# A change to a kernel

A Trainium2 kernel in raw Bass for eight cores. Each change is traced through the code before it is run; then its result is given, and at the end why.

## The inputs

From the reference program:

~~~python
D_MODEL = 1024
BATCH = 1
SEQ = 1024
DEPTH = 1
DEC_BATCH = 8
DEC_SEQ = 1
PAST_LEN = 1024
PAGE_SIZE = 128
HEAD_DIM = 64
W_MIX = D_MODEL
W_SB = W_MIX // 2
W_FOX = W_MIX - W_SB
H_SB = W_SB // HEAD_DIM
H_FOX = W_FOX // HEAD_DIM
N_HEADS = H_SB + H_FOX
D_FF = 4 * D_MODEL
N_META = 16
Q_BLOCK = 128
N_IN = 3 * W_SB + 3 * W_FOX + H_FOX
EPS = 1e-6
NEG = -1e30
FORGET_BIAS_INIT = 2.0
kernel_name = "hymba_stickbreaking_fox_decode_step"
_drawn_inputs = setup_inputs
def setup_inputs(seed: int = 0) -> dict:
    key = jax.random.key(seed)
    ks = jax.random.split(key, 24)
    n_pages = PAST_LEN // PAGE_SIZE
    n_used = DEC_BATCH * n_pages
    n_pool = n_used + (n_used + 3) // 4
    nrm = lambda k, shape, s=1.0: jax.random.normal(k, shape, jnp.float32) * s
    gain = lambda k, shape: 1.0 + nrm(k, shape, 0.05)
    page_table = jax.random.permutation(ks[5], n_pool)[:n_used].reshape(DEC_BATCH, n_pages).astype(jnp.int32)
    return {
        "x_prompt": nrm(ks[0], (BATCH, SEQ, D_MODEL)),
        "x_sample": nrm(ks[1], (DEC_BATCH, DEC_SEQ, D_MODEL)),
        "cache_k": nrm(ks[2], (DEPTH, n_pool, PAGE_SIZE, N_HEADS, HEAD_DIM)),
        "cache_v": nrm(ks[3], (DEPTH, n_pool, PAGE_SIZE, N_HEADS, HEAD_DIM)),
        "cache_logf": jax.nn.log_sigmoid(FORGET_BIAS_INIT + nrm(ks[4], (DEPTH, n_pool, PAGE_SIZE, H_FOX))),
        "page_table": page_table,
        "meta_tokens": nrm(ks[6], (N_META, D_MODEL)),
        "norm_attn": gain(ks[7], (DEPTH, D_MODEL)),
        "w_in": nrm(ks[8], (DEPTH, D_MODEL, N_IN), D_MODEL ** -0.5),
        "b_forget": FORGET_BIAS_INIT + nrm(ks[9], (DEPTH, H_FOX), 0.5),
        "q_norm": gain(ks[10], (DEPTH, HEAD_DIM)),
        "k_norm": gain(ks[11], (DEPTH, HEAD_DIM)),
        "out_norm_sb": gain(ks[12], (DEPTH, W_SB)),
        "out_norm_fox": gain(ks[13], (DEPTH, W_FOX)),
        "w_out": nrm(ks[14], (DEPTH, W_MIX, D_MODEL), W_MIX ** -0.5),
        "norm_mlp": gain(ks[15], (DEPTH, D_MODEL)),
        "w_up": nrm(ks[16], (DEPTH, D_MODEL, D_FF), D_MODEL ** -0.5),
        "w_down": nrm(ks[17], (DEPTH, D_FF, D_MODEL), D_FF ** -0.5),
    }
def setup_inputs(seed=0):
    import zlib
    import numpy as np
    out = dict(_drawn_inputs(seed))
    spreads = {}
    factors = {}
    for name, (base, spread) in spreads.items():
        noise = np.random.default_rng([zlib.crc32(name.encode()), seed]).standard_normal(out[name].shape)
        drawn = base * np.exp(spread * noise) if base else spread * noise
        out[name] = __import__('jax').numpy.asarray(drawn.astype(out[name].dtype))
    for name, factor in factors.items():
        out[name] = (out[name] * factor).astype(out[name].dtype)
    return out
~~~

## The kernel

This version passes the check below. Parts that the changes do not touch are left out, as marked.

~~~python
from contextlib import ExitStack
import numpy as np
import concourse.bass as bass
import concourse.mybir as mybir
from concourse.alu_op_type import AluOpType as ALU
F32 = mybir.dt.float32
F32R = mybir.dt.float32r
BF16 = mybir.dt.bfloat16
I32 = mybir.dt.int32
ACT = mybir.ActivationFunctionType
AX = mybir.AxisListType
CORES = 8
P = 128
D = 1024
KT = D // P
SEQ, META = 1024, 16
TP = META + SEQ
SAMPLE = TP
T = TP + 2
OWN = SEQ // CORES
NQ = OWN + 1
HD = 64
NH, H_FOX = 16, 8
PAIRS = NH // 2
SB_PAIRS = PAIRS // 2
GROUPS = 4
GW = D // GROUPS
NBLK = 9
PAGES, PAGE = 8, 128
# ... lines 30 to 35 left out
CHUNKS = [(0, 348), (348, 696), (696, T)]
ROWS = [(0, 512), (512, 1024), (1024, TP)]
RAW = 4
# ... lines 39 to 49 stand in the diff
def key_jobs(p):
    return [("K", p, ci) for ci in range(len(CHUNKS))]
# ... lines 52 to 57 left out
FILL = {
# ... lines 59 to 77 left out
JOBS = [(n, job) for n in sorted(FILL) for job in FILL[n]]
JOB = {job: i for i, (_, job) in enumerate(JOBS)}
BY_ACT = ("own_sum", "V", "q_sum", "N", "spread", "o_sum")
# ... lines 81 to 105 stand in the diff
    if item[0] == "V":
        return JOB[("V", item[1] - 1, NBLK - 1)] + 1 if item[1] else 0
    return JOB[("K", item[1] - 1, len(CHUNKS) - 1)] + 1 if item[1] else 0
UNITS = [(which, half, page) for half in range(2) for which in "kv" for page in range(PAGES)]
# ... lines 110 to 124 left out
        slot, count = unit_arrived(("v", half, page))
# ... lines 126 to 135 left out
def f(ap):
    return ap.bitcast(F32)
def flat(ap):
    return ap.rearrange("p a b -> p (a b)")
class Memory:
    def __init__(self, nc, stack):
        self.nc, self.stack = nc, stack
    def buf(self, name, *shape, dtype=F32):
        return self.stack.enter_context(self.nc.sbuf_tensor("sb_" + name, [P, *shape], dtype))
    def sem(self, name):
        return self.stack.enter_context(self.nc.semaphore(name))
    def sems(self, name, n):
        return [self.sem(f"{name}{i}") for i in range(n)]
def decoder(nc, d):
    with ExitStack() as keep:
        m = Memory(nc, keep)
        ps = keep.enter_context(nc.psum_tensor("ps", [P, 8, 512], F32))
        b = dict(
# ... lines 154 to 160 stand in the diff
            tokens = Memory(nc, st)
            b |= dict(h_hi=tokens.buf("h_hi", KT, T, dtype=F32R), h_lo=tokens.buf("h_lo", KT, T, dtype=F32R))
        b["late"] = m.buf("late", 2 * KT * T)
        with ExitStack() as st:
            attention_phase(nc, d, b, s, Memory(nc, st))
        with ExitStack() as st:
# ... lines 167 to 173 stand in the diff
        a=m.buf("a", T), w=m.buf("w", 2, T), turned=m.buf("turned", NBLK, P), q=m.buf("q", PAIRS, NQ),
# ... lines 175 to 182 stand in the diff
        part=m.buf("part", 1), rows_f=m.buf("rows_f", 3, PAGES), rows=m.buf("rows", 3, PAGES, dtype=I32),
        lfp=m.buf("lfp", PAGES, H_FOX), mx=m.buf("mx", 2), nmx=m.buf("nmx", 2), den=m.buf("den", 2), rden=m.buf("rden", 2),
        dec_s=m.buf("dec_s", 2, PAGES, H_FOX), dec_sp=m.buf("dec_sp", PAGES, H_FOX), dec_t=m.buf("dec_t", PAGES, H_FOX),
# ... lines 186 to 196 stand in the diff
    constants(nc, d, b, s)
    with nc.Block() as block:
        heads_sync(block, d, b, s)
        heads_pool(block, d, b, s)
        heads_scalar(block, b, s)
        heads_vector(block, b, s)
# ... lines 203 to 232 stand in the diff
            sp.dma_start(b["own_col"][:, :], d["own_col"]).then_inc(s["loads"], 16)
        @block.gpsimd
        def _(pool):
# ... lines 236 to 246 left out
        def _(act):
            act.preload_act_table_set("natural_log_exp_and_others")
        @block.tensor
        def _(pe):
# ... lines 251 to 253 left out
        def _(dve):
            dve.memset(b["ones"][:, :], 1.0).then_inc(s["ones"], 1)
            dve.memset(b["negones"][:, :], -1.0)
# ... lines 257 to 263 stand in the diff
            dve.memset(b["blockones"][0:HD, 0:HD], 1.0)
            dve.memset(b["blockones"][HD:P, HD:P], 1.0)
            dve.wait_ge(s["built"], 4)
            dve.tensor_copy(b["part"][:, :], b["part_i"][:, 0:1]).then_inc(s["copied"], 1)
            dve.tensor_copy(b["identb"][:, :], b["ident"][:, :])
            dve.tensor_copy(b["sel"][0:H_FOX, :], b["ident"][0:H_FOX, 0:H_FOX])
            dve.tensor_copy(b["sel"][32:32 + H_FOX, :], b["ident"][32:32 + H_FOX, 32:32 + H_FOX])
# ... lines 271 to 284 stand in the diff
                sp.wait_ge(s["job"], JOB[("O", 2 * before[1] + 1)] + 1)
# ... lines 286 to 293 stand in the diff
                    load_late(sp, d, b, s, late)
# ... lines 295 to 300 left out
    sp.dma_start(late_tile(b, i), d["w_late"][N_OUT + i]).then_inc(s["late_in"][i % LATE], 16)
def heads_pool(block, d, b, s):
    @block.gpsimd
    def _(pool):
# ... lines 305 to 324 left out
        def values_out(g):
            pool.wait_ge(s["act_empty"], emptied(("V", g, NBLK - 1)))
# ... lines 327 to 345 stand in the diff
        for page in range(PAGES):
# ... lines 347 to 349 left out
        pool.wait_ge(s["gate"], 1)
# ... lines 351 to 378 left out
        pool.wait_ge(s["nl_out"], 16)
# ... lines 380 to 402 stand in the diff
            act.wait_ge(s["job"], i + 1)
            kind = job[0]
            if kind == "own_sum":
                act.activation(b["rown"][:, :], bank[:, 0:NQ], ACT.Ln, scale=1.0 / D, bias=eps[:, :]
                               ).then_inc(s["act_empty"], 1)
                act.wait_ge(s["act_empty"], emptied(job))
                act.activation(b["rown"][:, :], b["rown"][:, :], ACT.Exp, scale=-0.5).then_inc(s["rown"], 1)
            elif kind == "V":
                _, g, blk = job
                rows = P if blk < NBLK - 1 else T - SEQ
# ... lines 413 to 418 stand in the diff
                act.activation(flat(b["q_sq"][:, :, :]), bank[:, 0:2 * NQ], ACT.Ln, scale=1.0 / HD, bias=eps[:, :]
                               ).then_inc(s["act_empty"], 1)
            elif kind == "N":
                t0, t1 = CHUNKS[job[2]]
                act.activation(b["norm"][:, t0:t1], bank[:, 0:t1 - t0], ACT.Ln, scale=1.0 / HD, bias=eps[:, :]
                               ).then_inc(s["act_empty"], 1)
            elif kind == "o_sum":
                act.activation(b["o_root"][:, :], bank[:, 0:NQ], ACT.Ln, scale=2.0 / D, bias=eps[:, :]
                               ).then_inc(s["act_empty"], 1)
                act.wait_ge(s["act_empty"], emptied(job))
                act.activation(b["o_root"][:, :], b["o_root"][:, :], ACT.Exp, scale=-0.5).then_inc(s["o_root"], 1)
            elif kind == "spread":
                if job[1]:
                    act.wait_ge(s["dec_k"], PAGES)
                act.activation(b["q_spread"][:, :], bank, ACT.Copy).then_inc(s["act_empty"], 1)
# ... lines 434 to 440 left out
        def queries_ready(p):
            if p >= SB_PAIRS:
                act.wait_ge(s["q_done"], (p - SB_PAIRS) // 2 + 1)
            else:
                act.wait_ge(s["dve_empty"], emptied(("q", p)))
        def keys_ready(p):
            if p >= SB_PAIRS:
# ... lines 448 to 497 stand in the diff
        queries_ready(0)
# ... lines 499 to 501 left out
        for n in range(NH):
# ... lines 503 to 589 left out
            if n == 9:
                act.wait_ge(s["dve_empty"], emptied(("dec_out", 0)))
                act.wait_ge(s["o_moved"], NH // 2)
                act.activation(b["o_sq"][:, :, :], b["o"][:, 0:SB_PAIRS, :], ACT.Square).then_inc(s["o_sq2"], 1)
def own_value(b):
    return b["q_spread"][:, :].rearrange("p (g n) -> p g n", g=2)
# ... lines 596 to 608 stand in the diff
            kind = job[0]
# ... lines 610 to 615 left out
            elif kind == "K":
                _, p, ci = job
                t0, t1 = CHUNKS[ci]
# ... lines 619 to 688 left out
        def keys_low(p, h):
            at, other = slice(h * HD, (h + 1) * HD), slice((1 - h) * HD, (2 - h) * HD)
# ... lines 691 to 695 left out
            dve.tensor_tensor(b["ks"][other, h, :], b["k"][at, 0:TP], f(b["ks"][at, h, :]), ALU.subtract).then_inc(s["ks_lo"], 1)
        def later_pages(x, which):
            sums = b["after"][:, which]
            dve.memset(sums[:, PAGES - 1, :], 0.0).then_inc(s["after"], 1)
# ... lines 700 to 727 stand in the diff
        dve.wait_ge(s["copied"], 4)
        dve.tensor_scalar(b["rows_f"][:, 2, :], b["page_f"][:, :], float(PAGE), b["part"][:, :], ALU.mult, ALU.add
                          ).then_inc(s["copied"], 1)
        dve.wait_ge(s["copied"], 5)
# ... lines 732 to 735 left out
        dve.tensor_copy(b["rows"][:, :, :], b["rows_f"][:, :, :]).then_inc(s["rows"], 1)
        dve.wait_ge(s["built"], 5)
        dve.tensor_copy(ramp, ramp_i.bitcast(I32)).then_inc(s["ramp"], 1)
        dve.wait_ge(s["ramp"], 1)
        dve.tensor_scalar(b["mask_sb"][:, :], ramp, b["own_col"][:, :], NEG, ALU.is_le, ALU.mult).then_inc(s["masks"], 1)
# ... lines 741 to 760 stand in the diff
                                 ).then_inc(s["gate"], 1)
        dve.wait_ge(s["gate"], 1)
        dve.tensor_copy(b["lf_new"][0:H_FOX, :], lf[:, SAMPLE:SAMPLE + 1])
        dve.memset(total[:, 0:1], 0.0)
        dve.tensor_tensor_scan(total[:, 1:TP], lf[:, 0:TP - 1], lf[:, 0:TP - 1], 0.0, ALU.add, ALU.min
                               ).then_inc(s["decay_sum"], 1)
# ... lines 767 to 774 stand in the diff
        split_low(SPLIT_AT[-1][3])
# ... lines 776 to 839 left out
                dve.scalar_tensor_tensor(k, k, b["qk_gain"][:, 1:2], b["norm"][:, 0:T], ALU.mult, ALU.mult
                                         ).then_inc(s["k_done"], 1)
# ... lines 842 to 849 left out
                dve.tensor_reduce(b["o_part"][:, :], b["o_sq"][:, :, :].rearrange("p k t -> p t k"), AX.X, ALU.add
                                  ).then_inc(s["o_part"], 1)
# ... lines 852 to 868 left out
                    dve.scalar_tensor_tensor(b["on"][:, k, :], b["o"][:, k, :], gain[:, 2 * KT + k:2 * KT + k + 1],
                                             b["o_root"][:, :], ALU.mult, ALU.mult).then_inc(s["on"], 1)
# ... lines 871 to 879 left out
            dve.tensor_copy(b["turned"][:, 4:8, :], ps[:, TURN_BANKS[1], :].rearrange("p (j t) -> p j t", j=4)
                            ).then_inc(s["turn_dve"], 1)
# ... lines 882 to 885 left out
                dve.scalar_tensor_tensor(q, q, b["qk_gain"][:, 0:1], b["q_sq"][:, :, :], ALU.mult, ALU.mult
                                         ).then_inc(s["q_done"], 1)
            if n == NH - 1:
                empty(("dec_out", 1))
def three_passes(pe, out, hi, lo, start, stop):
    pe.matmul(out, hi[0], hi[1], start=start, stop=False, skip_group_check=True)
    pe.matmul(out, hi[0], lo[1], start=False, stop=False, skip_group_check=True)
    return pe.matmul(out, lo[0], hi[1], start=False, stop=stop, skip_group_check=True)
def heads_tensor(block, b, s):
    ps, psf = b["ps"], b["psf"]
    @block.tensor
    def _(pe):
        def run(job):
            i = JOB[job]
            bank = ps[:, JOB_BANKS[i % 2], :]
            kind = job[0]
            if i >= 2:
                before = JOBS[i - 2][1]
                pe.wait_ge(s["act_empty" if before[0] in BY_ACT else "dve_empty"], emptied(before))
            if kind == "own_sum":
                pe.wait_ge(s["own_sum"], 1)
                last = pe.matmul(bank[:, 0:NQ], b["ones"][:, :], b["own_sq"][:, :], start=True, stop=True)
            elif kind == "V":
                _, g, blk = job
# ... lines 910 to 924 stand in the diff
                raw_ready(pe, s, PLACE[job])
                pe.wait_ge(s["h_own"], 1)
                h_own = b["norm"]
                for k in range(KT):
                    last = pe.matmul(bank[:, 0:NQ], b["raw"][:, PLACE[job] % RAW, k * P:(k + 1) * P],
                                     h_own[:, k * NQ:(k + 1) * NQ], start=(k == 0), stop=(k == KT - 1))
            elif kind == "o_sum":
                pe.wait_ge(s["o_part"], 1)
                last = pe.matmul(bank[:, 0:NQ], b["ones"][:, :], b["o_part"][:, :], start=True, stop=True)
# ... lines 934 to 1043 left out
        def values(n):
# ... lines 1045 to 1051 left out
            for blk in order:
# ... lines 1053 to 1057 left out
                elif blk == NBLK - 1:
                    pe.wait_ge(s["turn_act"], 2 * n + 2)
# ... lines 1060 to 1100 stand in the diff
                run(job)
# ... lines 1102 to 1109 left out
def mlp_phase(nc, d, b, s, m):
    N_UP, N_DOWN = FT, KT * (FF // D)
    ps = b["ps"]
    on, sq, part, root = m.buf("on2", SB_PAIRS, NQ), m.buf("sq", SB_PAIRS, NQ), m.buf("part2", NQ), m.buf("root", NQ)
# ... lines 1114 to 1120 left out
    gain = b["gains"]
# ... lines 1122 to 1125 left out
    with nc.Block() as block:
# ... lines 1127 to 1170 left out
                dve.tensor_tensor(x1[:, k, :], x1[:, k, :], b["x_own"][:, k, :], ALU.add).then_inc(added, 1)
# ... lines 1172 to 1183 left out
        def _(pe):
# ... lines 1185 to 1214 left out
            for t in range(KT):
                if t >= 2:
                    pe.wait_ge(scaled, t - 1)
                for quarter in range(FF // D):
                    i = N_UP + t * (FF // D) + quarter
                    ready(pe, i)
                    for k in range(KT):
# ... lines 1222 to 1224 left out
                        last = pe.matmul(ps[:, 4 + t % 2, 0:NQ], tile(i)[:, k * P:(k + 1) * P], u[:, j, :], start=(j == 0),
                                         stop=(j == FT - 1))
                    last.then_inc(down, 1)
# ... lines 1228 to 1234 stand in the diff
    d["pages"] = nc.dram_tensor("pages", [PAGES], I32, kind="ExternalInput").ap()
    d |= {n: nc.dram_tensor(n, shape, F32, kind="ExternalOutput").ap() for n, shape in outputs.items()}
    decoder(nc, d)
def kernel(x_prompt, x_sample, cache_k, cache_v, cache_logf, page_table, meta_tokens, norm_attn, w_in, b_forget, q_norm,
# ... lines 1239 to 1241 left out
    arr = np.ascontiguousarray
    x_prompt, x_sample, meta = np.asarray(x_prompt)[0], np.asarray(x_sample)[:, 0], np.asarray(meta_tokens)
    w_in, w_out, w_up, w_down = (np.asarray(w)[0] for w in (w_in, w_out, w_up, w_down))
# ... lines 1245 to 1247 left out
        return w.reshape(r // P, P, c // P, P).transpose(2, 1, 0, 3).reshape(c // P, P, r)
    starts = np.cumsum([0, 512, 512, 512, 512, 512, 512])
# ... lines 1250 to 1255 stand in the diff
    out = w_out.reshape(2, SB_PAIRS, P, KT // 2, 2, P).transpose(0, 3, 2, 4, 1, 5).reshape(N_OUT, P, D)
    w_late = arr(np.concatenate([out, tiles(w_up), down]))
    columns = lambda g: np.asarray(g).reshape(-1, P).T
# ... lines 1259 to 1265 stand in the diff
        cache_logf=arr(np.asarray(cache_logf).reshape(n_pool * PAGE, H_FOX)))
    tokens = np.concatenate([meta, x_prompt])[::-1]
    zero = np.zeros((1, D), np.float32)
    maps = []
    for c in range(CORES):
        x_all = np.concatenate([tokens, x_sample[c:c + 1], zero]).T.reshape(KT, P, T)
        own = np.concatenate([x_prompt[c::CORES], x_sample[c:c + 1]]).T.reshape(KT, P, NQ).transpose(1, 0, 2)
        own_col = (SEQ - 1 - c - CORES * np.arange(OWN)).astype(np.float32).reshape(P, 1)
# ... lines 1274 to 1293 left out
~~~

## The check

Each version is built for the chip and then run in the instruction-level simulator with its race detector on. The run must end, and the outputs must be finite and agree with the reference within bounds. A version can fail by a data race, a semaphore race, a deadlock, NaN or inf, wrong values, a read of memory that it has not written, or a refusal by the build. The simulator fills memory that was never written with NaN and refuses most reads of bytes that still belong to an earlier tile.

## Change 1, to the kernel above

~~~diff
--- before.py
+++ after.py
@@ -39,11 +39,13 @@
 LATE = 16
 CACHE = 6
 Z_BANK, TURN_BANKS, OUT_BANK, JOB_BANKS = 0, (3, 7), 4, (5, 6)
-GATE_BANKS, SUM_BANK = (2, 3, 4), 5
-FRONT_BANKS, FRONT_BLOCKS = (0, 1), 4
-GATE_LO = 32
+WARM_BANK = 5
+FRONT_BANKS = (0, 1, 2, 3, 4, 7)
+FRONT_BLOCKS, ARRIVING = len(FRONT_BANKS), 5
+GATED = GW + H_FOX
+HALF = 4 * GATED
+SUM_COL = GATED + 8
 WARM_UP = 8
-SUMS_AT = 6
 def first_query(block):
     return max(0, OWN - (P // CORES) * (block + 1))
 TURN_FROM = first_query(3)
@@ -81,25 +83,51 @@
 def emptied(job):
     act = job[0] in BY_ACT
     return sum((o[0] in BY_ACT) == act for _, o in JOBS[:JOB[job] + 1])
-STREAM = ([("x", 0), ("V", 0, 0), ("x", 1), ("x", 2), ("x", 3), ("V", 0, 1)] + [("x", k) for k in range(4, KT)]
-          + [("q", 0), ("K", 0), ("q", 1), ("K", 1), ("q", 2),
+FIRST = [("x", 0), ("V", 0, 0), ("x", 1), ("x", 2), ("x", 3), ("V", 0, 1)] + [("x", k) for k in range(4, KT)]
+STREAM = ([("q", 0), ("K", 0), ("q", 1), ("K", 1), ("q", 2),
           ("q", 3), ("V", 1, 0), ("V", 1, 1), ("K", 2), ("q", 4), ("q", 5), ("K", 3), ("q", 6), ("q", 7), ("V", 2, 0),
           ("V", 2, 1), ("K", 4), ("K", 5), ("V", 3, 0), ("V", 3, 1), ("K", 6), ("K", 7)]
           + [("W", i) for i in range(KT)])
 PLACE = {item: i for i, item in enumerate(STREAM)}
 N_OUT = KT
-FRONT = KT + 2
 WEIGHTS = [item for item in STREAM if item[0] in "VKq"]
-SPLITS = [s for s in STREAM if s[0] in "KV"]
+SPLITS = [("V", 0, 0), ("V", 0, 1)] + [s for s in STREAM if s[0] in "KV"]
 SPLIT_AT = {-1: [("V", 0, 0), ("V", 0, 1), ("K", 0), ("K", 1)], 0: [("V", 1, 0), ("V", 1, 1)], 1: [("K", 2)], 3: [("K", 3)],
             4: [("V", 2, 0), ("V", 2, 1)], 5: [("K", 4)], 7: [("K", 5)], 8: [("V", 3, 0), ("V", 3, 1)], 9: [("K", 6)],
             11: [("K", 7)]}
 EARLY_SPLITS = (3, 7)
 assert [s for n in sorted(SPLIT_AT) for s in SPLIT_AT[n]] == SPLITS
-POOL_TILES = (1, 3, 5)
-ACT_TILES = tuple(k for k in range(KT) if k not in POOL_TILES)
-def split_slot(item):
-    return item[2] if item[0] == "V" else 2
+SQUARES = 3
+ACT_FRONT = [("hi", 0), ("square", 0), ("V", 0, 0), ("hi", 1), ("square", 1), ("hi", 2), ("square", 2), ("hi", 3), ("V", 0, 1),
+             ("hi", 4), ("square", 3), ("hi", 5), ("square", 4), ("hi", 6), ("hi", 7), ("square", 5), ("square", 6), ("square", 7)]
+DVE_FRONT = [("lo", 0), ("V", 0, 0), ("lo", 1), ("add", 1), ("lo", 2), ("lo", 3), ("add", 2), ("V", 0, 1), ("lo", 4), ("add", 3),
+             ("lo", 5), ("lo", 6), ("add", 4), ("lo", 7), ("add", 5), ("add", 6), ("add", 7)]
+def value_width(g):
+    return GW if g else GATED
+def split_place(b, item):
+    at = item[2] * HALF if item[0] == "V" else 2 * HALF
+    width = 4 * value_width(item[1]) if item[0] == "V" else D
+    return slice(at, at + width)
+def value_weights(b, g, k):
+    at = k // 4 * HALF + k % 4 * value_width(g)
+    return [b[n][:, at:at + value_width(g)] for n in ("w_hi", "w_lo")]
+def split_source(b, item):
+    if item[:2] == ("V", 0):
+        return b["cache"][:, :, :].rearrange("p s n -> p (s n)")[:, item[2] * HALF:(item[2] + 1) * HALF]
+    return b["raw"][:, PLACE[item] % RAW, 0:D]
+def split_arrived(eng, s, item):
+    if item[:2] == ("V", 0):
+        eng.wait_ge(s["v0_in"][item[2]], 16)
+    else:
+        raw_ready(eng, s, PLACE[item])
+def x_tile(b, k):
+    if k < RAW:
+        return b["raw"][:, k, :]
+    return b["v"][:, :, :, :].rearrange("p g j n -> p (g j n)")[:, (k - RAW) * T:(k - RAW + 1) * T]
+def square_of(b, k):
+    if k % SQUARES == 2:
+        return b["rstd"][:, :]
+    return b["w"][:, k % SQUARES, :] if k else b["norm"][:, 0:T]
 def split_count(item):
     return SPLITS.index(item) + 1
 def split_before(item):
@@ -154,7 +182,7 @@
             ps=ps, psf=ps[:, :, :].rearrange("p b n -> p (b n)"),
             raw=m.buf("raw", RAW, T), x_own=m.buf("x_own", KT, NQ), o=m.buf("o", KT, NQ), gains=m.buf("gains", 3 * KT),
             ident=m.buf("ident", P), ones=m.buf("ones", P), eps=m.buf("eps", 1), one=m.buf("one", 1))
-        s = dict(raw_in=m.sems("raw_in", RAW), loads=m.sem("loads"), first_loads=m.sem("first_loads"), late_in=m.sems("late_in", LATE))
+        s = dict(raw_in=m.sems("raw_in", RAW), x_in=m.sems("x_in", KT - RAW), v0_in=m.sems("v0_in", 2), loads=m.sem("loads"), first_loads=m.sem("first_loads"), late_in=m.sems("late_in", LATE))
         s |= dict(cache_in=m.sems("cache_in", PAGES), lf_in=m.sem("lf_in"), nl_out=m.sem("nl_out"), k_out=m.sem("k_out"),
                   v_out=m.sems("v_out", 2))
         with ExitStack() as st:
@@ -167,7 +195,7 @@
             mlp_phase(nc, d, b, s, Memory(nc, st))
 def attention_phase(nc, d, b, s, m):
     b |= dict(
-        w_hi=m.buf("w_hi", 3, D, dtype=F32R), w_lo=m.buf("w_lo", 3, D, dtype=F32R),
+        w_hi=m.buf("w_hi", 2 * HALF + D, dtype=F32R), w_lo=m.buf("w_lo", 2 * HALF + D, dtype=F32R),
         v=m.buf("v", 2, NBLK, GW), k=m.buf("k", T), ks=m.buf("ks", 2, TP, dtype=F32R), qs=m.buf("qs", 2, 2, OWN, dtype=F32R), norm=m.buf("norm", NBLK * P), rstd=m.buf("rstd", T),
         mask_sb=m.buf("mask_sb", TP, dtype=BF16), mask_fox=m.buf("mask_fox", TP, dtype=BF16),
         decay=m.buf("decay", TP, dtype=F32R), sel=m.buf("sel", H_FOX, dtype=F32R),
@@ -175,8 +203,7 @@
         cache=m.buf("cache", CACHE, D // 2), o_part=m.buf("o_part", NQ),
         o_root=m.buf("o_root", NQ), q_spread=m.buf("q_spread", D // 2),
         blockones=m.buf("blockones", P), ntri=m.buf("ntri", P), later=m.buf("later", P), negones=m.buf("negones", 1),
-        identb=m.buf("identb", P, dtype=BF16), gate_w=m.buf("gate_w", KT, H_FOX),
-        gate_parts=m.buf("gate_parts", KT, GATE_LO + H_FOX, dtype=F32R),
+        identb=m.buf("identb", P, dtype=BF16), gate_tok=m.buf("gate_tok", NBLK, H_FOX),
         rcol=m.buf("rcol", NBLK), rown=m.buf("rown", NQ), own_sq=m.buf("own_sq", NQ), q_sq=m.buf("q_sq", 2, NQ),
         qk_gain=m.buf("qk_gain", 2), bias=m.buf("bias", 1), lf_new=m.buf("lf_new", 1), own_col=m.buf("own_col", 1),
         page=m.buf("page", PAGES, dtype=I32), page_f=m.buf("page_f", PAGES), part_i=m.buf("part_i", 2, dtype=I32),
@@ -186,11 +213,11 @@
         dec_own=m.buf("dec_own", SB_PAIRS), dec_mx=m.buf("dec_mx", H_FOX), dec_m8=m.buf("dec_m8", 1),
         dec_f=m.buf("dec_f", 2, H_FOX), dec_m=m.buf("dec_m", 2, H_FOX), after=m.buf("after", 2, PAGES, H_FOX), dec_den=m.buf("dec_den", 3, H_FOX), new_w=m.buf("new_w", H_FOX))
     b |= dict(o_sq=b["q"][:, 0:SB_PAIRS, :], on=b["q"][:, 0:SB_PAIRS, :])
-    names = ("ones built filled copied x_sq x_hi x_lo summed gate_hi gate_lo gate_proj h_own own_sq own_sum sums "
-             "rcol_log rstd_log rstd rcol rown gate_scaled gate_biased gate_exp gate_cap gate_log gate decay_sum "
+    names = ("ones built filled copied x_sq x_hi x_lo summed gate_tok gate_proj h_own own_sq own_sum col_sums sums "
+             "rstd rcol rown gate_biased gate_exp gate_cap gate_log gate decay_sum "
              "decay_hi decay_lo w_hi w_lo job act_empty dve_empty z e_done capped l_done softplus scanned x_done p_done "
              "mx nmx p_raw rden turn turn_act turn_dve pv o_moved q_sq q_norm q_done k_sq k_norm k_done ks_hi ks_lo "
-             "qs_hi qs_lo own_in sq_pool front_v front_moved added_pool decay_zero ramp masks o_sq2 o_part o_root on "
+             "qs_hi qs_lo own_in front_v front_moved decay_zero ramp masks o_sq2 o_part o_root on "
              "rows cache_prod after dec_k weighed page_sum weighed_dve page_sum_dve own_value dec_exp dec_cap dec_log "
              "dec_sp dec_w own_prod dec_mx dec_e dec_part dec_m dec_f dec_fe o_pages dec_scaled dec_rden new_w").split()
     s |= {n: m.sem(n) for n in names}
@@ -203,30 +230,33 @@
         heads_tensor(block, b, s)
 def load_raw(sp, d, b, s, i):
     slot = i % RAW
-    if STREAM[i][0] == "x":
-        sp.dma_start(b["raw"][:, slot, :], d["x_all"][STREAM[i][1]]).then_inc(s["raw_in"][slot], 16)
-    elif STREAM[i][0] == "W":
+    if STREAM[i][0] == "W":
         sp.dma_start(b["raw"][:, slot, 0:D], d["w_late"][STREAM[i][1]]).then_inc(s["raw_in"][slot], 16)
     else:
         sp.dma_start(b["raw"][:, slot, 0:D], d["w_first"][WEIGHTS.index(STREAM[i])]).then_inc(s["raw_in"][slot], 16)
 def raw_ready(eng, s, i):
-    eng.wait_ge(s["raw_in"][i % RAW], 16 * (i // RAW + 1))
-N_LOADS, N_FIRST_LOADS = 4, 2
+    eng.wait_ge(s["raw_in"][i % RAW], 16 * (i // RAW + 2))
+def x_landed(s, k):
+    return s["raw_in"][k] if k < RAW else s["x_in"][k - RAW]
+def load_first(sp, d, b, s, item):
+    if item[0] == "x":
+        sp.dma_start(x_tile(b, item[1]), d["x_all"][item[1]]).then_inc(x_landed(s, item[1]), 16)
+    else:
+        sp.dma_start(split_source(b, item), d["w_v0"][item[2]]).then_inc(s["v0_in"][item[2]], 16)
+N_LOADS = 4
 def front_buffers(b):
-    v = b["v"][:, :, :, :].rearrange("p g j n -> p (g j n)")
-    return v[:, 0:T], b["a"][:, 0:KT * NQ], v[:, NBLK * GW:NBLK * GW + TP], v[:, NBLK * GW + TP:NBLK * GW + 2 * TP]
+    return b["a"][:, 0:KT * NQ], b["turned"][:, :, :].rearrange("p j t -> p (j t)")[:, 0:TP], b["k"][:, 0:TP]
 def warm_up(pe, b, times):
     for _ in range(times):
-        pe.matmul(b["ps"][:, SUM_BANK, 0:P], b["ones"][:, :], b["ones"][:, :], start=True, stop=True)
+        pe.matmul(b["ps"][:, WARM_BANK, 0:P], b["ones"][:, :], b["ones"][:, :], start=True, stop=True)
 def constants(nc, d, b, s):
-    _, _, ramp, _ = front_buffers(b)
     with nc.Block() as block:
         @block.sync
         def _(sp):
             sp.dma_start(b["gains"][:, :], d["gains"]).then_inc(s["first_loads"], 16)
-            sp.dma_start(b["gate_w"][:, :, :], d["w_gate"]).then_inc(s["first_loads"], 16)
-            for i in range(RAW):
-                load_raw(sp, d, b, s, i)
+            for item in FIRST:
+                load_first(sp, d, b, s, item)
+            sp.dma_start(b["x_own"][:, :, :], d["x_own"]).then_inc(s["own_in"], 16)
             sp.dma_start(b["page"][:, :], d["pages"].partition_broadcast(P)).then_inc(s["loads"], 16)
             sp.dma_start(b["qk_gain"][:, :], d["qk_gain"]).then_inc(s["loads"], 16)
             sp.dma_start(b["bias"][0:H_FOX, :], d["b_forget"]).then_inc(s["loads"], 16)
@@ -257,7 +287,6 @@
             dve.memset(b["one"][:, :], 1.0)
             dve.memset(b["eps"][:, :], EPS)
             dve.memset(b["blockones"][:, :], 0.0).then_inc(s["copied"], 1)
-            dve.memset(f(b["gate_parts"][:, :, :]), 0.0)
             dve.memset(f(b["sel"][:, :]), 0.0).then_inc(s["copied"], 1)
             dve.memset(b["norm"][:, T:], 0.0)
             dve.wait_ge(s["copied"], 2)
@@ -271,14 +300,11 @@
 def heads_sync(block, d, b, s):
     @block.sync
     def _(sp):
-        for i in range(RAW, len(STREAM)):
-            before = STREAM[i - RAW]
+        for i in range(len(STREAM)):
+            before = STREAM[i - RAW] if i >= RAW else ("x", i)
             if before[0] == "x":
                 sp.wait_ge(s["x_lo"], before[1] + 1)
-                if before[1] in POOL_TILES:
-                    sp.wait_ge(s["sq_pool"], POOL_TILES.index(before[1]) + 1)
-                else:
-                    sp.wait_ge(s["x_sq"], ACT_TILES.index(before[1]) + 1)
+                sp.wait_ge(s["x_sq"], before[1] + 1)
             elif before[0] == "q":
                 sp.wait_ge(s["job"], JOB[before] + 1)
             elif before[0] == "W":
@@ -286,8 +312,6 @@
             else:
                 sp.wait_ge(s["w_lo"], split_count(before))
             load_raw(sp, d, b, s, i)
-            if i == FRONT - 1:
-                sp.dma_start(b["x_own"][:, :, :], d["x_own"]).then_inc(s["own_in"], 16)
             if STREAM[i] == ("W", RAW - 1):
                 sp.wait_ge(s["job"], JOB[("K", PAIRS - 1, len(CHUNKS) - 1)] + 1)
                 for late in range(EARLY):
@@ -327,19 +351,10 @@
             pool.dma_start(d["v_out"][g, 0:SEQ].rearrange("(j p) n -> p j n", p=P), b["v"][:, g % 2, 0:NBLK - 1, :]
                            ).then_inc(s["v_out"][g % 2], 16)
             pool.dma_start(d["v_out"][g, SEQ:], b["v"][0:META + 1, g % 2, NBLK - 1, :]).then_inc(s["v_out"][g % 2], 16)
-        spare, _, ramp, _ = front_buffers(b)
-        sums = b["rstd"]
+        _, ramp, _ = front_buffers(b)
         pool.memset(f(b["decay"][:, :]), 0.0).then_inc(s["decay_zero"], 1)
-        for i, k in enumerate(POOL_TILES):
-            raw_ready(pool, s, PLACE[("x", k)])
-            x = b["raw"][:, PLACE[("x", k)] % RAW, :]
-            if i >= 2:
-                pool.wait_ge(s["added_pool"], i - 1)
-            pool.tensor_tensor(spare if i else sums[:, :], x, x, ALU.mult).then_inc(s["sq_pool"], 1)
-            if i:
-                pool.wait_ge(s["sq_pool"], i + 1)
-                pool.tensor_tensor(sums[:, :], sums[:, :], spare, ALU.add).then_inc(s["added_pool"], 1)
         pool.iota(ramp.bitcast(I32), [[1, TP]], base=0, channel_multiplier=0).then_inc(s["built"], 1)
+        pool.wait_ge(s["w_lo"], split_count(("V", 0, 1)))
         pool.wait_ge(s["rows"], 1)
         for u in range(CACHE):
             gather(u)
@@ -380,23 +395,25 @@
         pool.wait_ge(s["k_out"], 16 * PAIRS)
         for i in range(2):
             pool.wait_ge(s["v_out"][i], 32 * GROUPS // 2)
-SUM_COL = 32
 def row_sums(psf):
-    return psf[:, SUM_BANK * 512:SUM_BANK * 512 + T]
+    return psf[:, 0:T]
+def column_sums(ps):
+    return ps[:, FRONT_BANKS[0], SUM_COL:SUM_COL + NBLK]
 def front_values(ps, blk):
-    return ps[:, FRONT_BANKS[blk // 2], (blk % 2) * GW:(blk % 2 + 1) * GW]
+    return ps[:, FRONT_BANKS[blk], 0:GATED]
 def heads_scalar(block, b, s):
     ps, psf = b["ps"], b["psf"]
     gain, eps, one = b["gains"], b["eps"], b["one"]
-    _, own_sq, _, _ = front_buffers(b)
+    own_sq, _, _ = front_buffers(b)
     @block.scalar
     def _(act):
         def split_high(item):
-            raw_ready(act, s, PLACE[item])
+            split_arrived(act, s, item)
             if split_before(item):
                 act.wait_ge(s["job"], split_before(item))
-            act.activation(b["w_hi"][:, split_slot(item), :], b["raw"][:, PLACE[item] % RAW, 0:D], ACT.Copy
-                           ).then_inc(s["w_hi"], 1)
+            act.activation(b["w_hi"][:, split_place(b, item)], split_source(b, item), ACT.Copy).then_inc(s["w_hi"], 1)
+        def gate_columns(blk, rows, bank):
+            act.activation(b["gate_tok"][0:rows, blk, :], bank[0:rows, GW:GATED], ACT.Copy, scale=b["rcol"][0:rows, blk:blk + 1])
         def empty(job):
             i = JOB[job]
             bank = ps[:, JOB_BANKS[i % 2], :]
@@ -413,6 +430,8 @@
                 if blk == 0 and g >= 2:
                     act.wait_ge(s["pv"], 4 * (g - 1))
                     act.wait_ge(s["v_out"][g % 2], 32 * (g // 2))
+                if not g:
+                    gate_columns(blk, rows, bank)
                 act.activation(b["v"][0:rows, g % 2, blk, :], bank[0:rows, 0:GW], ACT.Copy,
                                scale=b["rcol"][0:rows, blk:blk + 1]).then_inc(s["act_empty"], 1)
             elif kind == "q_sum":
@@ -448,50 +467,57 @@
                 act.wait_ge(s["k_done"], p - SB_PAIRS + 1)
             else:
                 act.wait_ge(s["dve_empty"], emptied(("K", p, 2)))
-        act.wait_ge(s["first_loads"], 16 * N_FIRST_LOADS)
-        act.activation(b["gate_parts"][:, :, 0:H_FOX], b["gate_w"][:, :, :], ACT.Copy).then_inc(s["gate_hi"], 1)
-        for item in STREAM[:FRONT]:
-            if item[0] == "V":
-                split_high(item)
+        def front_empty(blk):
+            if blk >= ARRIVING:
+                gate_columns(blk, P, front_values(ps, blk))
+            act.activation(b["v"][:, 0, blk, :], front_values(ps, blk)[:, 0:GW], ACT.Copy, scale=b["rcol"][:, blk:blk + 1]
+                           ).then_inc(s["front_moved"], 1)
+        act.wait_ge(s["first_loads"], 16)
+        for kind, *at in ACT_FRONT:
+            if kind == "V":
+                split_high(("V", *at))
                 continue
-            k = item[1]
-            raw_ready(act, s, PLACE[item])
-            x = b["raw"][:, PLACE[item] % RAW, :]
-            act.activation(b["h_hi"][:, k, :], x, ACT.Copy, scale=gain[:, k:k + 1]).then_inc(s["x_hi"], 1)
-            if k in ACT_TILES:
-                i = ACT_TILES.index(k)
-                if i >= 3:
-                    act.wait_ge(s["summed"], i - 2)
-                act.activation(b["w"][:, i % 2, :] if i else b["norm"][:, 0:T], x, ACT.Square).then_inc(s["x_sq"], 1)
+            k, = at
+            x = x_tile(b, k)
+            if kind == "hi":
+                act.wait_ge(x_landed(s, k), 16)
+                act.activation(b["h_hi"][:, k, :], x, ACT.Copy, scale=gain[:, k:k + 1]).then_inc(s["x_hi"], 1)
+            else:
+                if k > SQUARES:
+                    act.wait_ge(s["summed"], k - SQUARES)
+                act.activation(square_of(b, k), x, ACT.Square).then_inc(s["x_sq"], 1)
         act.wait_ge(s["own_in"], 16)
         act.activation(own_sq, flat(b["x_own"][:, :, :]), ACT.Square).then_inc(s["own_sq"], 1)
+        act.wait_ge(s["col_sums"], 1)
+        act.activation(b["rcol"][:, :], column_sums(ps), ACT.Ln, scale=1.0 / D, bias=eps[:, :]).then_inc(s["rcol"], 1)
+        act.wait_ge(s["rcol"], 1)
+        act.activation(b["rcol"][:, :], b["rcol"][:, :], ACT.Exp, scale=-0.5).then_inc(s["rcol"], 1)
+        act.wait_ge(s["rcol"], 2)
+        act.wait_ge(s["front_v"], 1)
+        act.wait_ge(s["x_lo"], KT)
+        act.wait_ge(s["gate_tok"], 1)
+        for blk in range(ARRIVING):
+            front_empty(blk)
+        act.wait_ge(s["front_v"], 2)
+        for blk in range(ARRIVING, FRONT_BLOCKS):
+            front_empty(blk)
+        empty(("V", 0, 6))
+        split_high(SPLIT_AT[-1][2])
+        empty(("V", 0, 7))
         act.wait_ge(s["sums"], 1)
-        act.activation(b["rcol"][:, :], ps[:, SUM_BANK + 2, SUM_COL:SUM_COL + NBLK], ACT.Ln, scale=1.0 / D, bias=eps[:, :]
-                       ).then_inc(s["rcol_log"], 1)
-        act.activation(b["rstd"][:, :], row_sums(psf), ACT.Ln, scale=1.0 / D, bias=eps[:, :]).then_inc(s["rstd_log"], 1)
-        act.wait_ge(s["rcol_log"], 1)
-        act.activation(b["rcol"][:, :], b["rcol"][:, :], ACT.Exp, scale=-0.5).then_inc(s["rcol"], 1)
-        act.wait_ge(s["rstd_log"], 1)
+        act.activation(b["rstd"][:, :], row_sums(psf), ACT.Ln, scale=1.0 / D, bias=eps[:, :]).then_inc(s["rstd"], 1)
+        act.wait_ge(s["rstd"], 1)
         act.activation(b["rstd"][:, :], b["rstd"][:, :], ACT.Exp, scale=-0.5).then_inc(s["rstd"], 1)
-        act.wait_ge(s["rcol"], 1)
-        act.wait_ge(s["front_v"], 1)
-        for blk in range(FRONT_BLOCKS):
-            act.activation(b["v"][:, 0, blk, :], front_values(ps, blk), ACT.Copy, scale=b["rcol"][:, blk:blk + 1]
-                           ).then_inc(s["front_moved"], 1)
-        empty(("V", 0, 4))
+        empty(("V", 0, 8))
+        empty(("own_sum",))
         act.wait_ge(s["loads"], 16 * N_LOADS)
-        split_high(SPLIT_AT[-1][2])
-        act.wait_ge(s["gate_scaled"], 2 * len(CHUNKS) + 1)
-        act.activation(b["a"][0:H_FOX, :], b["a"][0:H_FOX, :], ACT.Identity, bias=b["bias"][0:H_FOX, :]
-                       ).then_inc(s["gate_biased"], 1)
+        act.wait_ge(s["gate_proj"], 1)
+        act.activation(b["a"][0:H_FOX, :], ps[0:H_FOX, 0:3, :].rearrange("p b n -> p (b n)")[:, 0:T], ACT.Identity,
+                       bias=b["bias"][0:H_FOX, :]).then_inc(s["gate_biased"], 1)
         act.wait_ge(s["gate_biased"], 1)
         act.activation(b["w"][0:H_FOX, 0, :], b["a"][0:H_FOX, :], ACT.Exp, scale=-1.0).then_inc(s["gate_exp"], 1)
-        empty(("V", 0, 5))
         act.wait_ge(s["gate_cap"], 1)
         act.activation(b["w"][0:H_FOX, 0, :], b["w"][0:H_FOX, 0, :], ACT.Ln, bias=one[0:H_FOX, :]).then_inc(s["gate_log"], 1)
-        for blk in range(6, NBLK):
-            empty(("V", 0, blk))
-        empty(("own_sum",))
         act.wait_ge(s["decay_zero"], 1)
         act.wait_ge(s["decay_sum"], 1)
         act.activation(b["decay"][0:H_FOX, :], b["a"][0:H_FOX, 0:TP], ACT.Copy).then_inc(s["decay_hi"], 1)
@@ -596,13 +622,13 @@
 def heads_vector(block, b, s):
     ps, psf = b["ps"], b["psf"]
     gain = b["gains"]
-    _, own_sq, ramp_i, ramp = front_buffers(b)
+    own_sq, ramp_i, ramp = front_buffers(b)
     @block.vector
     def _(dve):
         def split_low(item):
             dve.wait_ge(s["w_hi"], split_count(item))
-            dve.tensor_tensor(b["w_lo"][:, split_slot(item), :], b["raw"][:, PLACE[item] % RAW, 0:D],
-                              f(b["w_hi"][:, split_slot(item), :]), ALU.subtract).then_inc(s["w_lo"], 1)
+            dve.tensor_tensor(b["w_lo"][:, split_place(b, item)], split_source(b, item), f(b["w_hi"][:, split_place(b, item)]),
+                              ALU.subtract).then_inc(s["w_lo"], 1)
         def empty(job):
             i = JOB[job]
             bank = ps[:, JOB_BANKS[i % 2], :]
@@ -700,28 +726,22 @@
             for page in range(PAGES - 2, -1, -1):
                 dve.wait_ge(s["after"], which * PAGES + PAGES - 1 - page)
                 dve.tensor_tensor(sums[:, page, :], sums[:, page + 1, :], x[:, page + 1, :], ALU.add).then_inc(s["after"], 1)
-        dve.wait_ge(s["gate_hi"], 1)
-        dve.tensor_tensor(b["gate_parts"][:, :, GATE_LO:], b["gate_w"][:, :, :], f(b["gate_parts"][:, :, 0:H_FOX]), ALU.subtract
-                          ).then_inc(s["gate_lo"], 1)
         h_own = b["norm"][:, 0:KT * NQ].rearrange("p (k t) -> p k t", t=NQ)
         sums = b["norm"][:, 0:T]
-        for item in STREAM[:FRONT]:
-            if item[0] == "V":
-                split_low(item)
+        for kind, *at in DVE_FRONT:
+            if kind == "V":
+                split_low(("V", *at))
                 continue
-            k = item[1]
-            dve.wait_ge(s["x_hi"], k + 1)
-            dve.scalar_tensor_tensor(b["h_lo"][:, k, :], b["raw"][:, PLACE[item] % RAW, :], gain[:, k:k + 1], f(b["h_hi"][:, k, :]),
-                                     ALU.mult, ALU.subtract).then_inc(s["x_lo"], 1)
-            if k in ACT_TILES[1:]:
-                i = ACT_TILES.index(k)
-                dve.wait_ge(s["x_sq"], i + 1)
-                if i > 1:
-                    dve.wait_ge(s["summed"], i - 1)
-                dve.tensor_tensor(sums, sums, b["w"][:, i % 2, :], ALU.add).then_inc(s["summed"], 1)
-        dve.wait_ge(s["added_pool"], len(POOL_TILES) - 1)
-        dve.wait_ge(s["summed"], len(ACT_TILES) - 1)
-        dve.tensor_tensor(sums, sums, b["rstd"][:, :], ALU.add).then_inc(s["summed"], 1)
+            k, = at
+            if kind == "lo":
+                dve.wait_ge(s["x_hi"], k + 1)
+                dve.scalar_tensor_tensor(b["h_lo"][:, k, :], x_tile(b, k), gain[:, k:k + 1], f(b["h_hi"][:, k, :]),
+                                         ALU.mult, ALU.subtract).then_inc(s["x_lo"], 1)
+            else:
+                dve.wait_ge(s["x_sq"], k + 1)
+                if k > 1:
+                    dve.wait_ge(s["summed"], k - 1)
+                dve.tensor_tensor(sums, sums, square_of(b, k), ALU.add).then_inc(s["summed"], 1)
         dve.wait_ge(s["loads"], 16 * N_LOADS)
         dve.tensor_copy(b["page_f"][:, :], b["page"][:, :]).then_inc(s["copied"], 1)
         dve.tensor_scalar(b["qk_gain"][:, 0:1], b["qk_gain"][:, 0:1], SCALE, None, ALU.mult)
@@ -741,20 +761,21 @@
         dve.tensor_scalar(b["mask_fox"][:, :], ramp, b["own_col"][:, :], NEG, ALU.is_lt, ALU.mult).then_inc(s["masks"], 1)
         dve.wait_ge(s["own_sq"], 1)
         dve.tensor_reduce(b["own_sq"][:, :], own_sq.rearrange("p (k t) -> p t k", t=NQ), AX.X, ALU.add).then_inc(s["own_sum"], 1)
-        dve.wait_ge(s["rstd"], 1)
-        dve.wait_ge(s["own_sum"], 1)
-        dve.wait_ge(s["gate_proj"], 1)
-        for ci, (t0, t1) in enumerate(CHUNKS):
-            for part, out in ((0, b["a"]), (GATE_LO, b["k"])):
-                dve.tensor_tensor(out[0:H_FOX, t0:t1], ps[part:part + H_FOX, GATE_BANKS[ci], 0:t1 - t0],
-                                  b["rstd"][part:part + H_FOX, t0:t1], ALU.mult).then_inc(s["gate_scaled"], 1)
-        dve.wait_ge(s["gate_scaled"], 2 * len(CHUNKS))
-        dve.tensor_tensor(b["a"][0:H_FOX, :], b["a"][0:H_FOX, :], b["k"][0:H_FOX, :], ALU.add).then_inc(s["gate_scaled"], 1)
+        dve.wait_ge(s["rcol"], 2)
+        dve.wait_ge(s["front_v"], 1)
+        dve.tensor_tensor(b["gate_tok"][:, 0:ARRIVING, :], ps[:, 0:ARRIVING, GW:GATED],
+                          b["rcol"][:, 0:ARRIVING].unsqueeze(2).broadcast_to([P, ARRIVING, H_FOX]), ALU.mult
+                          ).then_inc(s["gate_tok"], 1)
+        dve.wait_ge(s["sums"], 1)
         dve.tensor_tensor(h_own, b["x_own"][:, :, :], gain[:, 0:KT].unsqueeze(2).broadcast_to([P, KT, NQ]), ALU.mult
                           ).then_inc(s["h_own"], 1)
         split_low(SPLIT_AT[-1][2])
+        dve.wait_ge(s["rown"], 1)
+        empty(("q", 0))
         dve.wait_ge(s["gate_exp"], 1)
         dve.tensor_scalar(b["w"][0:H_FOX, 0, :], b["w"][0:H_FOX, 0, :], BIG, None, ALU.min).then_inc(s["gate_cap"], 1)
+        dve.wait_ge(s["rstd"], 2)
+        empty(("K", 0, 0))
         dve.wait_ge(s["gate_log"], 1)
         lf, total = b["w"][0:H_FOX, 1, :], b["a"][0:H_FOX, :]
         dve.scalar_tensor_tensor(lf, b["w"][0:H_FOX, 0, :], -1.0, b["a"][0:H_FOX, :], ALU.mult, ALU.min
@@ -767,8 +788,7 @@
         dve.wait_ge(s["decay_hi"], 1)
         dve.tensor_tensor(b["decay"][32:32 + H_FOX, :], total[:, 0:TP], f(b["decay"][0:H_FOX, :]), ALU.subtract
                           ).then_inc(s["decay_lo"], 1)
-        empty(("q", 0))
-        for ci in range(len(CHUNKS)):
+        for ci in range(1, len(CHUNKS)):
             empty(("K", 0, ci))
         keys_low(0, 0)
         empty(("q", 1))
@@ -910,15 +930,15 @@
                 pe.wait_ge(s["w_lo"], split_count(("V", g, 1)))
                 t0, t1 = blk * P, min(T, (blk + 1) * P)
                 for k in range(KT):
-                    hi, lo = (b[n][:, k // 4, (k % 4) * GW:(k % 4 + 1) * GW] for n in ("w_hi", "w_lo"))
-                    last = three_passes(pe, bank[0:t1 - t0, 0:GW], (b["h_hi"][:, k, t0:t1], hi), (b["h_lo"][:, k, t0:t1], lo),
+                    hi, lo = value_weights(b, g, k)
+                    last = three_passes(pe, bank[0:t1 - t0, 0:value_width(g)], (b["h_hi"][:, k, t0:t1], hi), (b["h_lo"][:, k, t0:t1], lo),
                                         k == 0, k == KT - 1)
             elif kind == "K":
                 _, p, ci = job
                 pe.wait_ge(s["w_lo"], split_count(("K", p)))
                 t0, t1 = CHUNKS[ci]
                 for k in range(KT):
-                    hi, lo = (b[n][:, 2, k * P:(k + 1) * P] for n in ("w_hi", "w_lo"))
+                    hi, lo = (b[n][:, 2 * HALF + k * P:2 * HALF + (k + 1) * P] for n in ("w_hi", "w_lo"))
                     last = three_passes(pe, bank[:, 0:t1 - t0], (hi, b["h_hi"][:, k, t0:t1]), (lo, b["h_lo"][:, k, t0:t1]),
                                         k == 0, k == KT - 1)
             elif kind == "q":
@@ -1060,41 +1080,57 @@
                 last = pe.matmul(ps[h * HD:(h + 1) * HD, OUT_BANK, q0:OWN], b["v"][0:keys, g % 2, blk, col:col + HD],
                                  b["turned"][0:keys, blk, q0:OWN], start=(blk == order[0]), stop=(blk == order[-1]))
             last.then_inc(s["pv"], 1)
-        def sums_of_squares():
-            pe.wait_ge(s["summed"], len(ACT_TILES))
+        def column_sums_of_squares():
+            pe.wait_ge(s["summed"], KT - 1)
+            for blk in range(NBLK):
+                last = pe.matmul(column_sums(ps)[:, blk:blk + 1], b["norm"][:, blk * P:(blk + 1) * P], b["ones"][:, 0:1],
+                                 start=False, stop=True, skip_group_check=True)
+            last.then_inc(s["col_sums"], 1)
+        def row_sums_of_squares():
+            pe.wait_ge(s["front_moved"], 3)
+            pe.wait_ge(s["gate_tok"], 1)
             for t0, t1 in [(0, 512), (512, 1024), (1024, T)]:
-                pe.matmul(row_sums(psf)[:, t0:t1], b["ones"][:, :], b["norm"][:, t0:t1], start=True, stop=False,
-                          skip_group_check=True)
+                last = pe.matmul(row_sums(psf)[:, t0:t1], b["ones"][:, :], b["norm"][:, t0:t1], start=True, stop=True,
+                                 skip_group_check=True)
+            last.then_inc(s["sums"], 1)
+        def gate_turn():
+            pe.wait_ge(s["rstd"], 1)
+            pe.wait_ge(s["front_moved"], FRONT_BLOCKS)
+            pe.wait_ge(s["act_empty"], emptied(("V", 0, NBLK - 1)))
             for blk in range(NBLK):
-                last = pe.matmul(ps[:, SUM_BANK + 2, SUM_COL + blk:SUM_COL + blk + 1], b["norm"][:, blk * P:(blk + 1) * P],
-                                 b["ones"][:, 0:1], start=False, stop=True, skip_group_check=True)
-            last.then_inc(s["sums"], 1)
-        warm_up(pe, b, WARM_UP // 2)
-        pe.wait_ge(s["gate_lo"], 1)
+                rows = min(P, T - blk * P)
+                last = pe.transpose(psf[0:H_FOX, blk * P:blk * P + rows], b["gate_tok"][0:rows, blk, :], b["ident"][0:rows, 0:rows])
+            last.then_inc(s["gate_proj"], 1)
+        warm_up(pe, b, WARM_UP)
         for k in range(KT):
             pe.wait_ge(s["x_lo"], k + 1)
-            for ci, (t0, t1) in enumerate(CHUNKS):
-                pe.matmul(ps[0:GATE_LO + H_FOX, GATE_BANKS[ci], 0:t1 - t0], b["gate_parts"][:, k, :], b["h_hi"][:, k, t0:t1],
-                          start=(k == 0), stop=False, skip_group_check=True)
-                last = pe.matmul(ps[0:H_FOX, GATE_BANKS[ci], 0:t1 - t0], b["gate_parts"][:, k, 0:H_FOX], b["h_lo"][:, k, t0:t1],
-                                 start=False, stop=(k == KT - 1), skip_group_check=True)
-            if k == KT - 1:
-                last.then_inc(s["gate_proj"], 1)
-            if k == SUMS_AT:
-                sums_of_squares()
             pe.wait_ge(s["w_lo"], split_count(("V", 0, k // 4)))
-            hi, lo = (b[n][:, k // 4, (k % 4) * GW:(k % 4 + 1) * GW] for n in ("w_hi", "w_lo"))
-            for blk in range(FRONT_BLOCKS):
+            hi, lo = value_weights(b, 0, k)
+            for blk in range(ARRIVING):
                 t0, t1 = blk * P, (blk + 1) * P
                 last = three_passes(pe, front_values(ps, blk), (b["h_hi"][:, k, t0:t1], hi), (b["h_lo"][:, k, t0:t1], lo),
-                                    k == 0 and blk % 2 == 0, k == KT - 1)
+                                    k == 0, k == KT - 1)
             if k == KT - 1:
                 last.then_inc(s["front_v"], 1)
-        pe.wait_ge(s["rstd_log"], 1)
-        for job in FILL[-1]:
+        for blk in range(ARRIVING, FRONT_BLOCKS):
+            t0, t1 = blk * P, (blk + 1) * P
+            for k in range(KT):
+                hi, lo = value_weights(b, 0, k)
+                last = three_passes(pe, front_values(ps, blk), (b["h_hi"][:, k, t0:t1], hi), (b["h_lo"][:, k, t0:t1], lo),
+                                    k == 0, k == KT - 1)
+        last.then_inc(s["front_v"], 1)
+        run(("V", 0, 6))
+        column_sums_of_squares()
+        run(("V", 0, 7))
+        row_sums_of_squares()
+        run(("V", 0, 8))
+        run(("own_sum",))
+        run(("q", 0))
+        gate_turn()
+        for job in FILL[-1][5:]:
             run(job)
         pe.wait_ge(s["front_moved"], FRONT_BLOCKS)
-        pe.wait_ge(s["gate_scaled"], 2 * len(CHUNKS) + 1)
+        pe.wait_ge(s["gate_biased"], 1)
         scores(0)
         for n in range(NH):
             for job in FILL[n]:
@@ -1228,7 +1264,7 @@
 def build(nc, n_pool):
     inputs = dict(
         x_all=[KT, P, T], x_own=[P, KT, NQ], w_first=[len(WEIGHTS), P, D], w_late=[N_OUT + FT + KT * (FF // D), P, D],
-        w_gate=[P, KT, H_FOX], gains=[P, 3 * KT], qk_gain=[P, 2], b_forget=[H_FOX, 1], own_col=[P, 1],
+        w_v0=[2, P, HALF], gains=[P, 3 * KT], qk_gain=[P, 2], b_forget=[H_FOX, 1], own_col=[P, 1],
         cache_k=[n_pool * PAGE * 2, D // 2], cache_v=[n_pool * PAGE * 2, D // 2], cache_logf=[n_pool * PAGE, H_FOX])
     outputs = dict(y_out=[KT, P, NQ], k_out=[PAIRS, P, SAMPLE + 1], v_out=[GROUPS, SAMPLE + 1, GW], nl_out=[H_FOX, SAMPLE + 1])
     d = {n: nc.dram_tensor(n, shape, F32, kind="ExternalInput").ap() for n, shape in inputs.items()}
@@ -1250,6 +1286,7 @@
     q_sb, k_sb, v_sb, q_fx, k_fx, v_fx = (w_in[:, a:a + 512] for a in starts[:6])
     wq, wk = (np.concatenate([tiles(a), tiles(c)]) for a, c in ((q_sb, q_fx), (k_sb, k_fx)))
     wv = np.concatenate([v_sb, v_fx], axis=1).reshape(2, 4, P, GROUPS, GW).transpose(3, 0, 2, 1, 4).reshape(GROUPS, 2, P, D)
+    gated = np.concatenate([wv[0].reshape(2, P, 4, GW), w_in[:, starts[6]:].reshape(2, 4, P, H_FOX).transpose(0, 2, 1, 3)], axis=3)
     pick = {"q": lambda p: wq[p], "K": lambda p: wk[p], "V": lambda g, half: wv[g, half]}
     w_first = arr(np.stack([pick[kind](*at) for kind, *at in WEIGHTS]))
     down = tiles(w_down).reshape(KT, P, FF // D, D).transpose(0, 2, 1, 3).reshape(-1, P, D)
@@ -1259,7 +1296,7 @@
     gains = arr(np.concatenate([columns(norm_attn), columns(norm_mlp), columns(out_norm_sb), columns(out_norm_fox)], axis=1))
     qk_gain = arr(np.stack([np.tile(np.asarray(g)[0], 2) for g in (q_norm, k_norm)], axis=1))
     shared = dict(
-        w_first=w_first, w_late=w_late, w_gate=arr(w_in[:, starts[6]:].reshape(KT, P, H_FOX).transpose(1, 0, 2)), gains=gains,
+        w_first=w_first, w_late=w_late, w_v0=arr(gated.reshape(2, P, HALF)), gains=gains,
         qk_gain=qk_gain, b_forget=arr(np.asarray(b_forget).reshape(H_FOX, 1)),
         cache_k=arr(np.asarray(cache_k).reshape(n_pool * PAGE * 2, D // 2)),
         cache_v=arr(np.asarray(cache_v).reshape(n_pool * PAGE * 2, D // 2)),
~~~

### Trace

1. The hunks in order.
   - Constants: `FRONT_BANKS = (0, 1, 2, 3, 4, 7)`, six front blocks, `GATED = 264`, `HALF = 1056`, `SUM_COL = 272`, warm-up bank 5.
   - Stream: x tiles and V group 0 leave `STREAM`; `SPLITS` is rewritten to name V group 0 itself; `ACT_FRONT`, `DVE_FRONT` and address helpers are new.
   - Semaphores: `x_in`, `v0_in`, `gate_tok` and `col_sums` are added; seven gate, log and Pool names go.
   - Buffers: `w_hi`/`w_lo` become flat 3136; `gate_w` and `gate_parts` become `gate_tok`.
   - Loads: first items go to raw, `v` and `cache`; `raw_ready` counts one more; ramps move to `turned` and `k`.
   - Sync: the first four stream loads wait for x.
   - Pool: squares are removed; gathers wait on `w_lo`.
   - ScalarE, VectorE, TensorE: new front sequences; gates come from V columns 256:264 and are transposed back.
   - Host: `w_v0` replaces `w_gate`.

2. Space and shapes. `w_hi` and `w_lo` grow by 64 floats each, 512 B together. `gate_w` (256 B) and `gate_parts` (8*40*4 = 1280 B) go and `gate_tok` adds 288 B, so the total shrinks. Four x tiles in `v` need 4168 of 4608 floats. V0 in `cache` needs 2112 of 3072. The ramp needs 1040 of 1152 in `turned` and 1040 of 1042 in `k`. All fit.

3. Host layout. `wv[0].reshape(2, P, 4, GW)` joined with gate columns (2, P, 4, 8) gives rows of 264 per k, matching `k // 4 * HALF + k % 4 * value_width(g)`. For k = 5 that is 1056 + 264. For g = 1 the width is 256 and the half still starts at 1056, the same start that `split_place` gives. K starts at 2112 on both sides. `WEIGHTS` no longer contains V0, and `w_first` follows it.

4. Could a raw slot be overwritten or read early? Slot 0 receives x0 (count 16). Then i = 0 waits `x_lo` ≥ 1 and `x_sq` ≥ 1 before loading q0, taking the slot to 32, and `raw_ready(0)` waits for 16*2. i = 4 gives 48, again matching. The x wait of 16 can only be met by the x load, since the next load is issued after `x_lo`. `SPLITS` still agrees with `SPLIT_AT`: V00, V01, K0, K1, V10, V11, K2 and on.

5. The squares, by hand. Targets are 0 in `norm`, 1 in w[1], 2 in `rstd`, 3 in w[0], 4 in w[1], 5 in `rstd`, 6 in w[0], 7 in w[1]. Square 4 waits `summed` ≥ 1, so add 1 has read w[1]; square 5 waits 2; square 6 waits 3, so w[0] is free; square 7 waits 4. Add k waits `x_sq` ≥ k+1 and `summed` ≥ k-1.
   Can the two lists block each other? Square 4 follows hi 5, and add 1 needs only square 1 and lo 1. Square 5 follows hi 7 and needs add 2, behind lo 3. Square 6 needs add 3, behind the V01 split and lo 4, both already produced. Square 7 needs add 4, behind lo 6, and hi 6 has been issued. No cycle, and the final `summed` is 7 = `KT - 1`.

6. Moved storage. `v` holds x4..x7 until `front_empty`, which comes after `act.wait_ge(s["x_lo"], KT)`; the squares precede it and `col_sums` implies they finished. `cache` holds V0 until Pool passes `w_lo` ≥ 2, which implies both splits read it. The ramp is written by Pool and VectorE, and `masks` is computed before VectorE's K emptying. Reuse of `turned` lies behind the attention scores, whose mask waits are left out. `x_own` is loaded once and reaches VectorE through `own_sq`.

7. Front accumulation. The first pass with k = 0 has `start=True` in each of banks 0..4, then bank 7. Each block has its own bank, so no group clears another. Column sums use bank 0, columns 272..280, with `start=False`. The PSUM page of the Trainium skill says the first flagged matmul clears bits across the whole bank; block 0 set only 0..263, so 272..280 are clear and each is overwritten once. The last slice, `norm[:, 1024:1152]`, has its tail zeroed in `constants`, so the Ln input is finite with eps.

8. Bank collisions in 0..4. ScalarE reads the column sums after `col_sums`. VectorE reads banks 0..4 after `rcol` ≥ 2, hence after that read and after PE's last bank 0 write. ScalarE's `front_empty` waits `gate_tok` ≥ 1, so the two readers never meet. Meanwhile PE is in banks 7, 5 and 6. Row sums overwrite banks 0..2 only after `front_moved` ≥ 3 and `gate_tok` ≥ 1; ScalarE then reads banks 3 and 4 at most. Bank 7 is read after `front_v` ≥ 2. The collision rule of the Trainium skill's PSUM page is kept.

9. Does `gate_turn` overwrite row sums still being read? It waits `rstd` ≥ 1, which the Ln reading banks 0..2 raises. Its input blocks 0..4 come through `gate_tok`, which `row_sums_of_squares` already awaited; block 5 through `front_moved` = 6; blocks 6..8 through `act_empty`. `gate_columns` has no increment, but the following v copy on the same FIFO engine does. Each transpose has input [rows, 8], identity [rows, rows] and output [8, rows]; block 8 has 18 rows, so columns 0..1041 are all written, exactly what the `Identity` activation reads. A later fp32 transpose in one bank clears bits, not data.

10. After that, PE waits `gate_biased` before `scores(0)` reuses bank 0. `a` held own squares; the bias write follows `gate_proj`, which follows the `own_sum` matmul, hence the VectorE reduction. `w[0]` and `w[1]` are free once `summed` is 7.

11. Is there a deadlock in the middle? `FILL` is left out, but `FILL[-1][5:]` fits a list starting V6, V7, V8, own_sum, q0 if it uses `FRONT_BLOCKS`. PE: V6, column sums, V7, row sums. ScalarE: `rcol`, blocks 0..5, V6, K0 split, V7, then `sums`. Row sums need only three blocks moved. V8 needs V6 emptied; own_sum needs V7; q0 needs V8 and `h_own`. VectorE issues `h_own` after `sums`, before waiting on anything of q0, and `norm` is no longer read by then.
   `gate_turn` follows q0, and ScalarE awaits `gate_proj` only after V8 and own_sum. VectorE empties q0 after `rown`, then caps, then awaits `rstd` 2 and empties K(0,0). K(0,0) needs own_sum emptied and K0 split; K(0,1) needs q0 emptied; K(0,2) needs K(0,0) emptied. `gate_log` needs only `gate_cap`. The chain closes.

12. Operands. VectorE's `gate_tok` product has one PSUM input and one broadcast SBUF input, with SBUF output. Pool touches no PSUM. V outputs of 264 floats fit one bank. `first_loads` now counts one DMA, and ScalarE waits 16. `copied` loses only a memset that had no increment, so its counts hold. The removed semaphores have no use in the printed new code.

13. Weighing. No printed line shows a fault. The riskiest access is the reuse of banks 0..2 by row sums and then by the transposes; it is closed by `pe.wait_ge(s["front_moved"], 3)`, `pe.wait_ge(s["gate_tok"], 1)` and `pe.wait_ge(s["rstd"], 1)`. What remains is the left-out `FILL` and possible old waits in unseen lines. The forecast is that the version will pass.

Verdict before the run: it passes the check (chance of passing: 82 in 100).

### Result

The version passed the check. It also gave the right result on a Trainium2 chip.

## Why change 1 passed

A near version failed with a data race:

~~~text
PsumBankConflict: PSUM bank conflict (core 0): DVE READ(ps) and the earlier Activation READ(ps) both use PSUM bank 0, partitions 0-31, and nothing orders them: the earlier instruction is Activation instruction #22 and engine DVE is only synchronized with Activation instructions through #21.
Prior Instruction I-507 : ACT Activation wait:S[x_lo]>=8 out=[dt.float32@sb_v_set:[[4608, 128], [1, 256]]] in=[dt.float32@ps_set:[[4096, 128], [1, 256]], 0, dt.float32@sb_rcol_set:[[9, 128], [1, 1]], 0] func=ActivationFunctionType.Copy  update:S[front_moved]++1
[cut]
~~~

From that version to this one (the hunks that bear on the fault; 8 others are left out):

~~~diff
--- before.py
+++ after.py
@@ -488,10 +490,11 @@
         act.activation(own_sq, flat(b["x_own"][:, :, :]), ACT.Square).then_inc(s["own_sq"], 1)
         act.wait_ge(s["col_sums"], 1)
-        act.activation(b["rcol"][:, :], column_sums(ps), ACT.Ln, scale=1.0 / D, bias=eps[:, :]).then_inc(s["rcol_log"], 1)
-        act.wait_ge(s["rcol_log"], 1)
+        act.activation(b["rcol"][:, :], column_sums(ps), ACT.Ln, scale=1.0 / D, bias=eps[:, :]).then_inc(s["rcol"], 1)
+        act.wait_ge(s["rcol"], 1)
         act.activation(b["rcol"][:, :], b["rcol"][:, :], ACT.Exp, scale=-0.5).then_inc(s["rcol"], 1)
-        act.wait_ge(s["rcol"], 1)
+        act.wait_ge(s["rcol"], 2)
         act.wait_ge(s["front_v"], 1)
         act.wait_ge(s["x_lo"], KT)
+        act.wait_ge(s["gate_tok"], 1)
         for blk in range(ARRIVING):
             front_empty(blk)
~~~

Banks 0 to 4 have two readers. VectorE forms `gate_tok` in one product from `ps[:, 0:ARRIVING, GW:GATED]`, and ScalarE's `front_empty` copies columns 0 to 255 of the same banks into `v`. Both wait for `front_v` and the finished `rcol`, so without more they may run together. The columns are disjoint, but the PSUM page of the Trainium skill counts by bank and 32-partition quadrant, reads against reads included; the message applies the same rule.

`act.wait_ge(s["gate_tok"], 1)`, placed just before the `front_empty` loop, makes ScalarE start after VectorE's product completes. VectorE in turn waits for `rcol` 2, so it follows ScalarE's column-sum read in bank 0.

The near version lacks that `gate_tok` line. Its message names Activation instruction #22, I-507: `wait:S[x_lo]>=8`, output in `sb_v_set`, scalar `sb_rcol_set`, `update:S[front_moved]++1`. That is the first `front_empty` copy. VectorE was synchronized only through #21, likely the Exp that raises `rcol`. The VectorE instruction is not named; it is likely the `gate_tok` product.

The trace in hindsight. The forecast was right. Step 8 decided it: "`front_empty` waits `gate_tok` ≥ 1, so the two readers never meet" is the exact ordering whose absence the near run reports.

Step 8 has a false phrase: "ScalarE then reads banks 3 and 4 at most". Once `front_moved` is 3, blocks 3, 4 and 5 remain, in banks 3, 4 and 7, and `empty` then reads job banks 5 and 6. None is in 0 to 2, so the row sums stay safe. Its "Meanwhile PE is in banks 7, 5 and 6" is also inexact, without harm: `rcol` follows the column sums, which PE issues after its matmuls into bank 7, so bank 7 is no longer being written during VectorE's product.

Step 11 rested on a guess at the left-out `FILL[-1]`, and step 6 on left-out mask waits; the simulator pass settles both for that run, and the chip gave the right result.

To carry over. When a change gives VectorE and ScalarE different columns of the same PSUM banks, check that a semaphore orders the two reads on each shared bank and quadrant; waiting for the same producer does not.
